# A change to a kernel

A Trainium2 kernel in raw Bass. Each change is traced through the code before it is run; then its result is given, and at the end why.

## The inputs

From the reference program:

~~~python
D_MODEL = 1024
BATCH = 1
SEQ = 256
DEPTH = 2
DEC_BATCH = 8
DEC_SEQ = 16
PAST_LEN = 256
CHUNK = 64
MIX_WIDTH = D_MODEL
CONV_CH = 512
CONV_K = 31
POOL_CH = MIX_WIDTH - CONV_CH
POOL_WINDOWS = (2, 4, 8, 16)
POOL_GROUPS = 4
POOL_GC = POOL_CH // POOL_GROUPS
POOL_HIST = 15
D_FF = 2816
N_EXPERTS = 8
TOP_K = 2
EXPERT_FF = 2816
N_DENSE = (DEPTH + 1) // 2
N_MOE = DEPTH // 2
EPS = 1e-6
kernel_name = 'hybrid_conv_pool_stream_step'
_drawn_inputs = setup_inputs
def setup_inputs(seed: int = 0) -> dict:
    key = jax.random.key(seed)
    ks = jax.random.split(key, 24)
    f32 = jnp.float32
    def nrm(k, shape, s):
        return s * jax.random.normal(k, shape, f32)
    return {
        'x_prompt': nrm(ks[0], (BATCH, SEQ, D_MODEL), 1.0),
        'x_sample': nrm(ks[1], (DEC_BATCH, DEC_SEQ, D_MODEL), 1.0),
        'state_conv': nrm(ks[2], (DEPTH, DEC_BATCH, CONV_K - 1, CONV_CH), 0.5),
        'state_pool': nrm(ks[3], (DEPTH, DEC_BATCH, POOL_HIST, POOL_CH), 1.0),
        'norm_mix': 1.0 + nrm(ks[4], (DEPTH, D_MODEL), 0.05),
        'w_in': nrm(ks[5], (DEPTH, D_MODEL, 2 * CONV_CH + POOL_CH), D_MODEL ** -0.5),
        'conv_w': nrm(ks[6], (DEPTH, CONV_K, CONV_CH), CONV_K ** -0.5),
        'conv_b': nrm(ks[7], (DEPTH, CONV_CH), 0.02),
        'conv_ln_g': 1.0 + nrm(ks[8], (DEPTH, CONV_CH), 0.05),
        'conv_ln_b': nrm(ks[9], (DEPTH, CONV_CH), 0.02),
        'pool_w': nrm(ks[10], (DEPTH, POOL_GROUPS, POOL_GC, POOL_GC), POOL_GC ** -0.5),
        'pool_scale': 1.0 + nrm(ks[11], (DEPTH, POOL_CH), 0.1),
        'w_out': nrm(ks[12], (DEPTH, MIX_WIDTH, D_MODEL), MIX_WIDTH ** -0.5),
        'norm_ffn': 1.0 + nrm(ks[13], (DEPTH, D_MODEL), 0.05),
        'dense_w_gate': nrm(ks[14], (N_DENSE, D_MODEL, D_FF), D_MODEL ** -0.5),
        'dense_w_up': nrm(ks[15], (N_DENSE, D_MODEL, D_FF), D_MODEL ** -0.5),
        'dense_w_down': nrm(ks[16], (N_DENSE, D_FF, D_MODEL), D_FF ** -0.5),
        'router_w': nrm(ks[17], (N_MOE, D_MODEL, N_EXPERTS), D_MODEL ** -0.5),
        'router_b': nrm(ks[18], (N_MOE, N_EXPERTS), 0.01),
        'moe_w_gate': nrm(ks[19], (N_MOE, N_EXPERTS, D_MODEL, EXPERT_FF), D_MODEL ** -0.5),
        'moe_w_up': nrm(ks[20], (N_MOE, N_EXPERTS, D_MODEL, EXPERT_FF), D_MODEL ** -0.5),
        'moe_w_down': nrm(ks[21], (N_MOE, N_EXPERTS, EXPERT_FF, D_MODEL), EXPERT_FF ** -0.5),
        'norm_final': 1.0 + nrm(ks[22], (D_MODEL,), 0.05),
    }
def setup_inputs(seed=0):
    import zlib
    import numpy as np
    out = dict(_drawn_inputs(seed))
    spreads = {}
    factors = {}
    for name, (base, spread) in spreads.items():
        noise = np.random.default_rng([zlib.crc32(name.encode()), seed]).standard_normal(out[name].shape)
        drawn = base * np.exp(spread * noise) if base else spread * noise
        out[name] = __import__('jax').numpy.asarray(drawn.astype(out[name].dtype))
    for name, factor in factors.items():
        out[name] = (out[name] * factor).astype(out[name].dtype)
    return out
~~~

## The kernel

This version passes the check below. Parts that the changes do not touch are left out, as marked.

~~~python
from contextlib import ExitStack
import numpy as np
import concourse.bass as bass
from concourse import mybir
F32 = mybir.dt.float32
F32R = mybir.dt.float32r
I32 = mybir.dt.int32
U32 = mybir.dt.uint32
ALU = mybir.AluOpType
ACT = mybir.ActivationFunctionType
AXX = mybir.AxisListType.X
P = 128
D = 1024
KD = D // P
SEQ = 256
NSEQ, DSEQ = 8, 16
TOK = SEQ + NSEQ * DSEQ
NTB = TOK // P
CH = 512
NCB = CH // P
TAPS = 31
CHIST = TAPS - 1
# ... lines 23 to 29 left out
TILE = 2048
CSEG = CHIST + DSEQ
CEXT = CHIST + SEQ + NSEQ * CSEG
PSEG = PHIST + DSEQ
PEXT = PHIST + SEQ + NSEQ * PSEG
WIN = TOK
C_CB, C_LG, C_LB, C_PS, C_NF, C_CW = 0, 8, 16, 24, 32, 40
NPRM = C_CW + LAYERS * TAPS * NCB
# ... lines 38 to 40 left out
A_BLK, B_BLK, P_BLK = [0, 1, 8, 9], [2, 3, 10, 11], [4, 5, 6, 7]
WOUT_TILES = [2, 3, 0, 1]
WOUT_SLOT = [0, 1, 4, 5]
STATES = [(True, 0, 4), (True, 4, 4), (True, 0, 0), (False, 0, 3), (False, 3, 3), (False, 6, 2), (False, 0, 0)]
NST, NPST = len(STATES), 3
ST_BANK = [5, 2, 5, 6, 7, 0, 1]
PST_BUF = [0, 1, 1]
Z_BANK = [6, 7, 0, 1]
TB_ORDER = [2, 0, 1]
# ... lines 50 to 56 stand in the diff
def state_stores(i):
# ... lines 58 to 64 stand in the diff
GEN_WOUT = [[1] * 4, [8, 8, 9, 8]]
GEN_DENSE = [2, 2, 1, 1, 2, 2]
DENSE_UNITS = NF * NTB
PAIRS = NE // 2
NX = 6
MOE_SLOT = [2, 3, 0, 1, 4, 5]
MOE_GEN = [9, 9, 8, 8, 10, 9]
MOE_ORDER = [(0, k) for k in ("g0", "g1", "u0", "u1")]
for _c in range(1, NX - 1):
    MOE_ORDER += [(_c, k) for k in ("g0", "g1", "u0", "u1")] + [(_c - 1, "d0"), (_c - 1, "d1")]
# ... lines 75 to 88 left out
def build(nc, a):
    ctx = ExitStack()
    with ctx:
        base = 16512
        at = {}
        def place(name, floats, dt=F32, offset=None, parts=P):
            o = at["next"] if offset is None else offset
            t = nc.alloc_sbuf_tensor_at(name, [parts, floats], dt, offset=base + o)
            if offset is None:
                at["next"] = (o + floats * 4 + 31) // 32 * 32
            at[name] = o
            return t
        def sem(name):
            return ctx.enter_context(nc.semaphore(name))
        at["next"] = 0
        raw = place("raw", 6 * TILE)
        w_hi = place("w_hi", 6 * TILE, F32R)
        w_lo = place("w_lo", 6 * TILE, F32R)
        x = place("x", NTB * D)
        a_hi = place("a_hi", KD * TOK, F32R)
        a_lo = place("a_lo", KD * TOK, F32R)
        e_floats = NCB * (CEXT + PEXT)
        ext = place("ext", e_floats)
        ident = place("ident", P)
        mean_w = place("mean_w", P)
        prm = place("prm", NPRM)
        rw = place("rw", KD * NE)
        cinv = place("cinv", 16)
        stat = place("stat", 12)
        mhalf = place("mhalf", 1)
        ssq = place("ssq", 2 * NTB)
        s0 = (at["next"] + 31) // 32 * 32
        hist = place("hist", 3 * CH, offset=s0)
        pool_w = place("pool_w", NCB * P, offset=s0)
        sgm = place("sgm", WIN, offset=s0 + 2048)
        win_a = place("win_a", 271, offset=s0 + 3584)
# ... lines 125 to 130 stand in the diff
        ft_hi = place("ft_hi", 2 * FT, F32R, offset=at["ext"] + D * 4)
        ft_lo = place("ft_lo", 2 * FT, F32R, offset=at["ext"] + D * 4 + 2048)
        silu = place("silu", FT, offset=s0 + 4096)
        act_b = place("act_b", FT, offset=s0 + 5120)
        assert base + s0 + 6144 <= 229344
        oh, ol = at["a_hi"], at["a_lo"]
        xt = place("xt", KD * TOK, offset=oh)
        xT_hi = [place(f"xT_hi{i}", D, F32R, offset=oh + 4096 * i) for i in range(2)]
        xT_lo = [place(f"xT_lo{i}", D, F32R, offset=ol + 4096 * i) for i in range(2)]
# ... lines 140 to 175 left out
        h = ext[:, 0:NTB * D]
        onehot = ext[:, NTB * D:NTB * D + NTB * P]
        iota = ext[:, NTB * D + NTB * P + D:NTB * D + NTB * P + D + P]
        gbc = ext[:, NTB * D + NTB * P:NTB * D + NTB * P + D]
        xbuf = ext[:, 0:D]
        ybuf = ext[:, D:2 * D]
        back = [ext[:, 2 * D:3 * D], xbuf]
        x_rows = nc.dram_tensor("x_rows", (NE * NTB * P, D), F32, kind="Internal").ap()
        y_rows = nc.dram_tensor("y_rows", (NE * P, D), F32, kind="Internal").ap()
        ps = ctx.enter_context(nc.psum_tensor("ps", [P, 8, 512], F32))
        def cext(c):
            return ext[:, c * CEXT:(c + 1) * CEXT]
        def pext(g):
            o = NCB * CEXT + g * PEXT
            return ext[:, o:o + PEXT]
        def c_sample(c, off, n):
            return cext(c)[:, CHIST + SEQ:].rearrange("p (s t) -> p s t", t=CSEG)[:, :, off:off + n]
        def p_sample(g, off, n):
# ... lines 194 to 209 stand in the diff
        def state_rows(i):
            pooled, _, n = STATES[i]
            rows, seg = (PHIST, PSEG) if pooled else (CHIST, CSEG)
            return rows + seg * max(n - 1, 0)
        def state_cols(i, c):
            pooled, s, n = STATES[i]
            e = pext(c) if pooled else cext(c)
            hist_n, seg = (PHIST, PSEG) if pooled else (CHIST, CSEG)
            o = SEQ if n == 0 else hist_n + SEQ + s * seg + DSEQ
            return e[:, o:o + state_rows(i)]
        S = {n: sem(n) for n in (
# ... lines 221 to 227 left out
            "conv_step conv_a_done diag_ready pe_conv_done y_ready "
            "y_turned ve_ready ln_rstd_ready shift_ready yn_ready yn_turned c_done c_hi c_lo "
            "poolw_loaded z_in z_done z_hi z_lo "
            "wout_used y_blk x_added "
# ... lines 232 to 243 left out
        def slot(t, i):
            return t[:, i * TILE:(i + 1) * TILE]
        def load(sp, s, uses, src, rows):
            if not isinstance(uses, int) or uses > 0:
                sp.wait_ge(lo_ready[s], uses)
            sp.dma_start(slot(raw, s).rearrange("p (k n) -> p k n", k=rows), src).then_inc(loaded[s], 16)
        def make_hi(act, s, uses):
            act.wait_ge(loaded[s], uses * 16 + 16)
            act.activation(slot(w_hi, s), slot(raw, s), ACT.Copy).then_inc(hi_ready[s], 1)
        def make_lo(dve, s, uses):
            dve.wait_ge(hi_ready[s], uses + 1)
            dve.tensor_tensor(slot(w_lo, s), slot(raw, s), slot(w_hi, s).bitcast(F32), ALU.subtract)\
# ... lines 256 to 258 left out
        def ht_view(t, tb, half):
            four = t[:, half * 4 * TOK:(half + 1) * 4 * TOK].rearrange("p (k t) -> p k t", t=TOK)
            return four[:, :, tb * P:(tb + 1) * P]
# ... lines 262 to 271 left out
        class Dense:
# ... lines 273 to 275 left out
            def at(self, k):
# ... lines 277 to 292 left out
        class Item:
# ... lines 294 to 298 left out
            def at(self, c, kind):
# ... lines 300 to 332 left out
        PRM_ROWS = [(c, a[name].rearrange("l (k p) -> (l k) p", p=P)) for c, name in (
            (C_CB, "conv_b"), (C_LG, "conv_ln_g"), (C_LB, "conv_ln_b"), (C_PS, "pool_scale"))]
# ... lines 335 to 340 left out
        def sp_tile(sp, f, kind, c, c_expr):
            load(sp, f.slot(kind, c), f.uses(kind, c), dense_src(kind, c_expr), 2 if kind == "d" else KD)
        def sp_expert_tile(sp, it, c, kind):
            k, i = it.at(c, kind), int(kind[1])
            s = MOE_SLOT[k % 6]
            sp.wait_ge(lo_ready[s], it.uses(k))
            if kind[0] == "x":
                both = slot(raw, s).rearrange("p (k m n) -> p k m n", k=4, m=2)
                sp.dma_start(both[:, :, 0], of_expert(gate_rows, it.e, i)[:, :, 5 * 512:]).then_inc(loaded[s], 16)
                sp.dma_start(both[:, :, 1], of_expert(up_rows, it.e, i)[:, :, 5 * 512:]).then_inc(loaded[s], 16)
            elif kind[0] == "d":
                sp.dma_start(slot(raw, s).rearrange("p (k n) -> p k n", k=2),
                             of_expert(down_rows, it.e, 2 * c + i)).then_inc(loaded[s], 16)
            else:
                rows = gate_rows if kind[0] == "g" else up_rows
                sp.dma_start(slot(raw, s).rearrange("p (k n) -> p k n", k=4),
                             of_expert(rows, it.e, i)[:, :, c * 512:(c + 1) * 512]).then_inc(loaded[s], 16)
        def sp_dense(sp, f):
            def tiles(g, l, shift, k):
                for kind, c in g.tiles(l):
                    if c + shift < NF:
                        sp_tile(sp, g, kind, c, k + c)
            for l in f.units_of(0, 3):
                tiles(f, l, 0, 0)
            with sp.Fori(0, 3) as k:
                for l in f.units_of(3, 2):
                    tiles(f.at(k), l, 0, 2 * k)
            for l in f.units_of(3, 2):
                tiles(f.at(3), l, 6, 6)
        def units_loop(eng, f, fn):
# ... lines 371 to 374 left out
            with eng.Fori(0, rounds) as k:
                for l in f.units_of(head, 2):
                    g = f.at(k)
                    g.step = 2 * k
                    fn(g, l, 0)
            for l in f.units_of(head, 2):
                fn(f.at(rounds), l, 2 * rounds)
        def wanted(kind, c, shift, end=NF):
            return c + shift < (end if kind == "d" else end + 1)
        MAIN = [Item(e, e, 0) for e in range(NE)]
        def fullest(eng):
            eng.wait_ge(S["cnt_ready"], 1)
            return eng.value_load(cnt_i[0:1, NE:NE + 1], min_val=0, max_val=TOK)
        def mixture(eng, item, before=None, after=None):
            largest = None
            for it in MAIN:
# ... lines 391 to 399 left out
        dense = Dense(0)
        def overflow(eng, body, largest, after):
# ... lines 402 to 405 left out
            with eng.If(largest > P):
                with eng.Fori(0, NE) as e:
                    n = eng.value_load(cnt_i[0:1, bass.ds(e, 1)], min_val=0, max_val=TOK)
# ... lines 409 to 415 left out
        def _(sp):
            def store(l, i):
                pooled, s0_, n = STATES[i]
                sp.wait_ge(S["st_copied"], NST * l + i + 1)
                rows, seg = (PHIST, PSEG) if pooled else (CHIST, CSEG)
# ... lines 421 to 423 left out
                src = stage_p[b] if pooled else stage_c[:, b * CH:(b + 1) * CH]
                done = f"stp_stored{b}" if pooled else "stc_stored"
                for j in range(max(n, 1)):
                    sp.dma_start(dst[s0_ + j], src[j * seg:j * seg + rows, :]).then_inc(S[done], 16)
            xp = a["x_prompt"][0].rearrange("(t p) d -> t p d", p=P)
            rows = [xp[0], xp[1], a["x_sample"].rearrange("s t d -> (s t) d")]
            for tb in TB_ORDER:
                sp.dma_start(x[:, tb * D:(tb + 1) * D], rows[tb]).then_inc(S[f"x_loaded{tb}"], 16)
                if tb == TB_ORDER[1]:
                    sp.dma_start(gbc, GAINS[0].to_broadcast([P, D])).then_inc(S["gain_loaded"], 16)
            for l in range(LAYERS):
                w = a["w_in"][l].rearrange("(k p) n -> p k n", p=P)
                for s, t in zip(WIN_SLOT[l], WIN_TILES):
                    if l == 0 and s == 0:
                        for m in range(2):
                            sp.dma_start(block_of(raw, 0, m), w[:, :, t * 256 + m * P:t * 256 + (m + 1) * P])\
                              .then_inc(loaded[0] if m else S["first_loaded"], 16)
                        for n in range(LAYERS):
                            sp.dma_start(prm_rows[0:TAPS * NCB, (1 + n) * P:(2 + n) * P],
                                         a["conv_w"][n].rearrange("j (c p) -> (j c) p", p=P))\
                              .then_inc(S["prm_loaded_sp"], 16)
                        continue
                    load(sp, s, GEN_WIN[l][s], w[:, :, t * 256:(t + 1) * 256], KD)
                w = a["w_out"][l].rearrange("(t k p) n -> t p k n", p=P, k=2)
                for s, t in enumerate(WOUT_TILES):
                    load(sp, WOUT_SLOT[s], GEN_WOUT[l][s], w[t], 2)
# ... lines 450 to 461 stand in the diff
                if it.done is None:
                    return
                sp.wait_ge(S["y_stored"], 16 * 2 * NTB)
                sp.wait_ge(S["x_turned"], 2 * it.n)
                sp.dma_start(xbuf, x_rows.rearrange("(b p) d -> b p d", p=P)[bass.ds(NTB * it.e + it.blk, 1)]
                             .rearrange("o p d -> (o p) d")).then_inc(S["x_again"], 16)
                for c, kind in MOE_ORDER:
                    sp_expert_tile(sp, it, c, kind)
            for e, c, kind in list(MOE_MAIN)[2:]:
                sp_expert_tile(sp, MAIN[e], c, kind)
            mixture(sp, item)
        def act_square(act, n, i):
# ... lines 474 to 476 left out
            elif n < 4:
                act.wait_ge(S["x_added"], 6 * (n - 1) + 2 * i + 2)
            act.activation(ext[:, tb * D:(tb + 1) * D], x[:, tb * D:(tb + 1) * D], ACT.Square,
# ... lines 480 to 521 left out
        def expert_hi(act, it, k):
# ... lines 523 to 526 left out
            act.activation(slot(w_hi, s), slot(raw, s), ACT.Copy).then_inc(hi_ready[s], 1)
        def expert_silu(act, it, c):
            act.wait_ge(S["tile_used"], it.used(it.at(c, "g1" if c < 5 else "x1")))
# ... lines 530 to 542 left out
        def expert_y(act, it):
            act.wait_ge(S["tile_used"], it.used(it.at(5, "d0")))
# ... lines 545 to 548 left out
        def expert_ye(act, it):
            for i in range(2):
                if i == 0:
                    act.wait_ge(S["ye_half"], it.n - LAST + 1)
                else:
                    act.wait_ge(S["tile_used"], it.used(it.at(5, "d0")))
                act.activation(ye_hi[i][:, :], ps[:, i, :], ACT.Copy).then_inc(S["ye_hi_ready"], 1)
        @block.scalar
        def _(act):
# ... lines 558 to 561 left out
            for l in range(LAYERS):
# ... lines 563 to 566 left out
                def first_hi(m):
                    act.wait_ge(loaded[0] if m else S["first_loaded"], 16)
                    act.activation(block_of(w_hi, 0, m), block_of(raw, 0, m), ACT.Copy)\
# ... lines 570 to 577 left out
                if l == 0:
                    make_hi(act, 1, GEN_WIN[l][1])
                    act.wait_ge(S["prm_turned"], 1)
                    act.activation(prm[:, :], ps[:, 6, 0:NPRM], ACT.Copy).then_inc(S["prm_ready"], 1)
# ... lines 582 to 584 left out
                for c in range(NCB):
                    act.wait_ge(S["hist_turned"], NCB * l + c + 1)
                    act.activation(c_sample(c, 0, CHIST), ps[:, 2 + c, 0:240].rearrange("p (s t) -> p s t", t=CHIST),
# ... lines 588 to 590 left out
                def sigmoid(c):
# ... lines 592 to 594 left out
                    act.activation(sgm[:, :], ps[:, WIN_BANK[B_BLK[c]], 0:TOK], ACT.Sigmoid)\
# ... lines 596 to 608 left out
                def diagonals(i, first, end):
                    c = 2 + i
                    for j in range(first, end):
                        col = C_CW + (l * TAPS + j) * NCB + c
                        act.activation(diag[i][:, j * P:(j + 1) * P], ident[:, :], ACT.Copy,
                                       scale=prm[:, col:col + 1]).then_inc(S["diag_ready"], 1)
# ... lines 615 to 617 left out
                for g in range(NCB):
                    bank = WIN_BANK[P_BLK[g]]
                    act.wait_ge(S["blk_done"], 12 * l + P_BLK[g] + 1)
                    act.activation(pext(g)[:, PHIST:PHIST + SEQ], ps[:, bank, 0:SEQ], ACT.Copy)\
                       .then_inc(S["p_done"], 1)
                    act.activation(p_sample(g, PHIST, DSEQ), streams(ps[:, bank, SEQ:TOK]), ACT.Copy)\
# ... lines 624 to 633 left out
                act.dma_start(pool_w[:, :].rearrange("p (g d) -> p g d", g=NCB),
                              a["pool_w"][l].rearrange("g c d -> c g d")).then_inc(S["poolw_loaded"], 16)
                def bias(c):
                    return prm[:, C_CB + 4 * l + c:C_CB + 4 * l + c + 1]
                def normalize(i):
                    tb = TB_ORDER[i]
                    act.wait_ge(S["shift_ready"], NTB * l + i + 1)
                    act.activation(y_all(i), ln_psum(i), ACT.Identity, scale=ln_rstd[:, tb:tb + 1],
                                   bias=ln_shift[:, tb:tb + 1]).then_inc(S["yn_ready"], 1)
                def gain_silu(i):
                    act.wait_ge(S["yn_turned"], NTB * l + i + 1)
                    for c in range(NCB):
                        ins = act.activation(y_sb(i, c), ps[:, LN_BANK[i], c * P:(c + 1) * P], ACT.Silu,
                                             scale=prm[:, C_LG + 4 * l + c:C_LG + 4 * l + c + 1],
                                             bias=prm[:, C_LB + 4 * l + c:C_LB + 4 * l + c + 1])
                    ins.then_inc(S["c_done"], 1)
                    act.wait_ge(S["c_done"], NTB * l + i + 1)
                    act.activation(ht_view(a_hi, TB_ORDER[i], 0), y_all(i), ACT.Copy).then_inc(S["c_hi"], 1)
                act.wait_ge(lo_ready[2], GEN_WIN[l][2] + 1)
                for i in range(NPST, NST):
                    rows, b = state_rows(i), i - NPST
                    act.wait_ge(S["st_turned"], NST * l + i + 1)
                    act.activation(stage_c[0:rows, b * CH:(b + 1) * CH], ps[0:rows, ST_BANK[i], 0:CH], ACT.Copy)\
                       .then_inc(S["st_copied"], 1)
                make_hi(act, WOUT_SLOT[2], GEN_WOUT[l][2])
# ... lines 659 to 666 stand in the diff
                    if g == 3:
                        normalize(0)
                    act.activation(a_hi[:, (4 + g) * TOK:(5 + g) * TOK], ps[:, Z_BANK[g], 0:TOK], ACT.Copy,
                                   scale=prm[:, C_PS + 4 * l + g:C_PS + 4 * l + g + 1]).then_inc(S["z_hi"], 1)
                gain_silu(0)
                for i in range(2):
                    if l == 0:
# ... lines 674 to 690 stand in the diff
                gain_silu(1)
                gain_silu(2)
                if l == 0:
                    act_hT(act, n + 1, 0)
                    act_square(act, n + 1, 1)
                    act_square(act, n + 1, 2)
                    act_hT(act, n + 1, 1)
                    act_hT(act, n + 1, 2)
                else:
                    act_xT(act, 0)
                    act.wait_ge(S["wout_used"], 3)
                    expert_hi(act, MAIN[0], 2)
                    expert_hi(act, MAIN[0], 3)
                    act_square(act, n + 1, 1)
# ... lines 705 to 707 left out
                if l == 0:
                    act.wait_ge(S["wout_used"], 2)
                    units_loop(act, dense, lambda f, l, shift: act_unit(act, f, l, shift))
                    act_silu(act, dense, DENSE_UNITS - 1)
                    act_ft(act, dense, DENSE_UNITS - 1)
            first = MAIN[0]
            act.wait_ge(S["y_blk"], NTB * LAYERS)
# ... lines 715 to 718 left out
            def item(it):
                def ahead(c, kind):
                    k = it.at(c, kind) + 6
# ... lines 722 to 727 left out
                for c in range(NX):
                    if c:
                        expert_ft(act, it, c - 1)
                    elif it.follows:
                        expert_ft(act, MAIN[it.n - 1], 5)
                    if c < 5:
                        ahead(c, "g0")
                        ahead(c, "g1")
# ... lines 736 to 745 left out
                    elif it.follows:
                        before = MAIN[it.n - 1]
                        expert_hi(act, it, before.at(5, "d0") + 6)
                        expert_y(act, before)
                    if c == 1 and it.done is None and it.n == 0:
                        act.wait_ge(S["lg_ready"], 1)
                        for tb in range(NTB):
                            act.activation(gate[:, tb * NE:(tb + 1) * NE], lg[:, tb * NE:(tb + 1) * NE], ACT.Exp,
                                           bias=rmax[:, NTB + tb:NTB + tb + 1]).then_inc(S["exp_done"], 1)
# ... lines 755 to 792 left out
        def _(dve):
# ... lines 794 to 798 left out
            def mean_square(n, i):
                tb = TB_ORDER[i]
                dve.wait_ge(S["ssq_done"], NTB * n + i + 1)
                dve.tensor_scalar(stat[:, 3 + tb:4 + tb], stat[:, tb:tb + 1], 1.0 / D, EPS, ALU.mult, ALU.add)\
                   .then_inc(S["ms_ready"], 1)
            def norm_row(n, i):
# ... lines 805 to 810 left out
                dve.scalar_tensor_tensor(out=h[:, tb * D:(tb + 1) * D], in0=x[:, tb * D:(tb + 1) * D],
                                         scalar=stat[:, 6 + tb:7 + tb], in1=gbc, op0=ALU.mult, op1=ALU.mult)\
# ... lines 813 to 819 left out
            def gated(l, c):
# ... lines 821 to 824 left out
                dve.tensor_tensor(cext(c)[:, CHIST:CHIST + SEQ], ps[:, bank, 0:SEQ], sgm[:, 0:SEQ], ALU.mult)
                dve.tensor_tensor(c_sample(c, CHIST, DSEQ), streams(ps[:, bank, SEQ:TOK]), streams(sgm[:, SEQ:TOK]),
                                  ALU.mult).then_inc(S["gated"], 1)
            steps = [0]
            turn = {}
            def conv(l, *jobs):
                for t in range(max(end - first for _, _, first, end in jobs)):
                    for c, sample, first, end in jobs:
                        j = first + t
# ... lines 834 to 847 stand in the diff
                        ins.then_inc(S["conv_step"], 1)
                        steps[0] += 1
                        turn[c, sample] = steps[0]
            def moments(l, i):
                tb = TB_ORDER[i]
                dve.wait_ge(S["y_turned"], NTB * l + i + 1)
                link(dve.bn_stats(out=bn[:, 6 * tb:6 * tb + 6], in_=ps[:, LN_BANK[i], :]))
                link(dve.bn_aggr(out=mean_var[:, 2 * tb:2 * tb + 2], in_=bn[:, 6 * tb:6 * tb + 6]))
                dve.tensor_scalar(ln_ve[:, tb:tb + 1], mean_var[:, 2 * tb + 1:2 * tb + 2], EPS, None, ALU.add)\
                   .then_inc(S["ve_ready"], 1)
            def shift(l, i):
                tb = TB_ORDER[i]
                dve.wait_ge(S["ln_rstd_ready"], NTB * l + i + 1)
                dve.tensor_scalar(ln_shift[:, tb:tb + 1], mean_var[:, 2 * tb:2 * tb + 1], ln_rstd[:, tb:tb + 1], -1.0,
                                  ALU.mult, ALU.mult).then_inc(S["shift_ready"], 1)
            def c_low(l, i):
                tb = TB_ORDER[i]
                dve.wait_ge(S["c_hi"], NTB * l + i + 1)
                dve.tensor_tensor(ht_view(a_lo, tb, 0), y_all(i), ht_view(a_hi, tb, 0).bitcast(F32), ALU.subtract)\
                   .then_inc(S["c_lo"], 1)
            def tile_lo(f, kind, c):
                make_lo(dve, f.slot(kind, c), f.uses(kind, c))
            def act_mul(f, l):
# ... lines 871 to 873 left out
                dve.tensor_tensor(act_b[:, :], ps[:, f.bank(l), FT:2 * FT], silu[:, :], ALU.mult)\
# ... lines 875 to 893 left out
            def expert_act(it, c):
                dve.wait_ge(S["m_silu_done"], it.chunk(c))
                dve.wait_ge(S["tile_used"], it.used(it.at(c, "u1" if c < 5 else "x1")))
                up = ps[:, 5 + 2 * (c % 2), :] if c < 5 else ps[:, 4 + 2 * (c % 2), 256:512]
                dve.tensor_tensor(fact[:, 0:it.width(c)], up, fact[:, 0:it.width(c)], ALU.mult)\
# ... lines 899 to 919 left out
            def add_back(j):
# ... lines 921 to 925 left out
                dve.scalar_tensor_tensor(out=o, in0=back[j % 2], scalar=gate2[:, NTB * r + PLACE[tb]:NTB * r + PLACE[tb] + 1], in1=o,
                                         op0=ALU.mult, op1=ALU.add).then_inc(S["x_added"], 1)
            def add_expert(it):
                dve.wait_ge(S["x_added"], 6 * (it.n - LAST) + 24)
                for i in range(6):
# ... lines 931 to 933 left out
                    dve.scalar_tensor_tensor(out=o, in0=ps[:, 2 + i, :],
                                             scalar=gate[:, bass.ds(it.e + PLACE[tb] * NE, 1)], in1=o,
                                             op0=ALU.mult, op1=ALU.add).then_inc(S["x_added"], 1)
            def add_y(tb, bank):
                for dh in range(2):
                    o = x[:, tb * D + dh * 512:tb * D + dh * 512 + 512]
                    dve.tensor_tensor(o, o, ps[:, bank + dh, :], ALU.add).then_inc(S["x_added"], 1)
            dve.memset(mean_w[:, :], 1.0 / CH).then_inc(S["mean_w_ready"], 1)
            dve.memset(mhalf[:, :], -0.5).then_inc(S["mhalf_ready"], 1)
            for l in range(LAYERS):
                n = 2 * l
                if l == 0:
                    def first_lo(m):
                        dve.wait_ge(hi_ready[0] if m else S["first_hi"], 1)
                        dve.tensor_tensor(block_of(w_lo, 0, m), block_of(raw, 0, m), block_of(w_hi, 0, m).bitcast(F32),
# ... lines 949 to 964 left out
                else:
                    def add(i):
                        dve.wait_ge(S["down_done"], DENSE_UNITS - NTB + i + 1)
                        add_y(TB_ORDER[i], OUT_BANK[TB_ORDER[i]])
                    def add_down(i, dh):
# ... lines 970 to 974 left out
                        dve.tensor_tensor(o, o, ps[:, OUT_BANK[TB_ORDER[i]] + dh, :], ALU.add)\
                           .then_inc(S["x_added"], 1)
                    add(0)
                    ft_low(dense, DENSE_UNITS - 1)
# ... lines 979 to 999 left out
                dve.wait_ge(S["hist_ready"], 2 * NCB * (l + 1))
                conv(l, (0, True, 0, TAPS), (1, True, 0, TAPS), (0, False, 0, TAPS))
                dve.wait_ge(S["conv_step"], steps[0])
# ... lines 1003 to 1016 left out
                for g in range(NCB):
                    dve.wait_ge(S["z_hi"], 4 * l + g + 1)
                    o = (4 + g) * TOK
                    dve.scalar_tensor_tensor(out=a_lo[:, o:o + TOK], in0=ps[:, Z_BANK[g], 0:TOK],
                                             scalar=prm[:, C_PS + 4 * l + g:C_PS + 4 * l + g + 1],
                                             in1=a_hi[:, o:o + TOK].bitcast(F32), op0=ALU.mult,
# ... lines 1023 to 1028 left out
                def add(i):
                    dve.wait_ge(S["y_blk"], NTB * l + i + 1)
                    add_y(TB_ORDER[i], Y_BANK[TB_ORDER[i]])
                def early_lo(i):
                    if i == 0:
                        dve.wait_ge(S["pe_conv_done"], 2 * l + 2)
                    if l == 0:
                        tile_lo(dense, "gu"[i], 0)
                    else:
                        expert_lo(MAIN[0], i)
                n = 2 * l + 1
                add(0)
# ... lines 1041 to 1049 left out
                if l:
                    dve.wait_ge(S["rw_loaded"], 16)
                    g = prm[:, C_NF:C_NF + KD].unsqueeze(2).to_broadcast([P, KD, NE])
                    dve.tensor_tensor(rw[:, :].rearrange("p (k e) -> p k e", e=NE),
                                      rw_raw[:, :].rearrange("p (k e) -> p k e", e=NE), g, ALU.mult)\
                       .then_inc(S["rw_ready"], 1)
                early_lo(1)
                if l == 0:
                    dve_hT(n, 0)
                    add(1)
                    mean_square(n, 1)
                    norm_row(n, 1)
                    add(2)
# ... lines 1063 to 1066 left out
                    units_loop(dve, dense, dve_unit)
                    act_mul(dense, DENSE_UNITS - 1)
            def add_half(dh):
                o = x[:, TB_ORDER[2] * D + dh * 512:TB_ORDER[2] * D + dh * 512 + 512]
                dve.tensor_tensor(o, o, ps[:, Y_BANK[TB_ORDER[2]] + dh, :], ALU.add).then_inc(S["x_added"], 1)
            def route(place, i):
# ... lines 1073 to 1078 left out
                link(dve.scalar_tensor_tensor(out=own, in0=ps[:, LOGIT_BANK[i], 0:NE],
                                              scalar=stat[:, 6 + tb:7 + tb], in1=rb[:, :], op0=ALU.mult, op1=ALU.add))
# ... lines 1081 to 1084 left out
                link(dve.tensor_tensor(pair, pair, side[:, :], ALU.mult))
                link(dve.tensor_reduce(rank[:, i * NE:(i + 1) * NE],
                                       pair.rearrange("p (e j) -> p e j", j=2 * NE), AXX, ALU.add))
                dve.tensor_scalar(mask[:, i * NE:(i + 1) * NE], rank[:, i * NE:(i + 1) * NE], 2.0, None,
                                  ALU.is_lt).then_inc(S["mask_ready"], 1)
            def first_onehot(i):
                tb = TB_ORDER[i]
                return dve.tensor_scalar(onehot[:, tb * P:(tb + 1) * P], iota, post[:, i * NE:i * NE + 1],
                                         mask[:, i * NE:i * NE + 1], ALU.is_equal, ALU.mult)
            expert_lo(MAIN[0], 2)
            add(1)
# ... lines 1096 to 1099 left out
            expert_lo(MAIN[0], 3)
# ... lines 1101 to 1106 left out
            link(dve.tensor_scalar(post[:, 0:2 * NE], ps[:, 0, 0:2 * NE], float(CH), None, ALU.mult))
            first_onehot(0)
            first_onehot(1).then_inc(S["onehot_early"], 1)
            dve.wait_ge(S["y_blk"], NTB * LAYERS)
# ... lines 1111 to 1117 left out
            link(dve.tensor_scalar(post[:, 2 * NE:3 * NE], ps[:, 1, 0:NE], float(CH), None, ALU.mult))
            first_onehot(2).then_inc(S["onehot_ready"], 1)
            link(dve.tensor_scalar(cnt_f[:, 0:NE], ps[:, 1, NE:2 * NE], float(CH), None, ALU.mult))
            link(dve.tensor_reduce(cnt_f[:, NE:NE + 1], cnt_f[:, 0:NE], AXX, ALU.max))
            dve.tensor_copy(cnt_i[:, :], cnt_f[:, :]).then_inc(S["cnt_ready"], 1)
            link(dve.scalar_tensor_tensor(out=post[:, :], in0=post[:, :], scalar=1.0, in1=mask[:, 0:NTB * NE],
                                          op0=ALU.add, op1=ALU.mult))
# ... lines 1125 to 1129 left out
            dve.tensor_scalar(rmax[:, NTB:2 * NTB], rmax[:, 0:NTB], -1.0, None, ALU.mult).then_inc(S["lg_ready"], 1)
# ... lines 1131 to 1133 left out
            dve.tensor_tensor(xrow[:, :], posb[:, 0:n], e384[:, :], ALU.add)
            link(dve.tensor_tensor(yrow[:, :], posb[:, 0:n], e128[:, :], ALU.add))
            link(dve.scalar_tensor_tensor(out=yrow[:, :], in0=posb[:, 0:n], scalar=float(P), in1=yrow[:, :],
                                          op0=ALU.is_lt, op1=ALU.mult))
            for r in range(2):
                dve.scalar_tensor_tensor(out=picked[:, r * n:(r + 1) * n], in0=rank[:, :], scalar=float(r),
                                         in1=xrow[:, :], op0=ALU.is_equal, op1=ALU.mult)
                ins = dve.scalar_tensor_tensor(out=picked[:, (2 + r) * n:(3 + r) * n], in0=rank[:, :], scalar=float(r),
                                               in1=yrow[:, :], op0=ALU.is_equal, op1=ALU.mult)
            link(ins)
            link(dve.tensor_reduce(dest_f[:, :], picked[:, :].rearrange("p (t e) -> p t e", e=NE), AXX, ALU.add))
            link(dve.tensor_scalar(dest_f[:, 2 * NTB:], dest_f[:, 2 * NTB:], float(LAST * P), None, ALU.add))
            dve.tensor_copy(dest[:, :], dest_f[:, :]).then_inc(S["dest_ready"], 1)
            expert_lo(MAIN[0], 4)
            expert_lo(MAIN[0], 5)
            def gates():
                dve.wait_ge(S["exp_done"], NTB)
                link(dve.tensor_tensor(gate[:, :], gate[:, :], mask[:, 0:NTB * NE], ALU.mult))
                link(dve.tensor_reduce(rsum[:, 0:NTB], gate[:, :].rearrange("p (t e) -> p t e", e=NE), AXX, ALU.add))
                link(dve.reciprocal(rsum[:, NTB:2 * NTB], rsum[:, 0:NTB]))
                for tb in range(NTB):
                    ins = dve.tensor_scalar(gate[:, tb * NE:(tb + 1) * NE], gate[:, tb * NE:(tb + 1) * NE],
                                            rsum[:, NTB + tb:NTB + tb + 1], None, ALU.mult)
                link(ins)
                for r in range(2):
                    ins = dve.scalar_tensor_tensor(out=picked[:, r * n:(r + 1) * n], in0=rank[:, :], scalar=float(r),
                                                   in1=gate[:, :], op0=ALU.is_equal, op1=ALU.mult)
# ... lines 1161 to 1220 left out
            def norm_halves(n):
                for i in range(2 * NTB):
# ... lines 1223 to 1226 left out
                    dve.scalar_tensor_tensor(out=h[:, o:o + 512], in0=x[:, o:o + 512], scalar=stat[:, 6 + tb:7 + tb],
                                             in1=gbc[:, dh * 512:(dh + 1) * 512], op0=ALU.mult, op1=ALU.mult)\
# ... lines 1229 to 1241 left out
        def _(pe):
# ... lines 1243 to 1250 left out
            def blk(ap, i, width=TOK):
# ... lines 1252 to 1260 left out
            def logits(i, halves=(0, 1)):
                tb = TB_ORDER[i]
                for k in [k for k in range(KD) if k // 4 in halves]:
# ... lines 1264 to 1268 left out
                    o = (4 * xt_home(i, k // 4) + k % 4) * TOK + tb * P
# ... lines 1270 to 1273 left out
            def keep_warm(n, bank, s):
                for _ in range(n):
                    pe.matmul(ps[:, bank, :], w_hi[:, s * TILE:s * TILE + P], w_hi[:, s * TILE:s * TILE + 512],
# ... lines 1277 to 1281 left out
            def unit_gu(f, l, between=None):
                c, i = divmod(l, NTB)
                tb = TB_ORDER[i]
                if i == 0:
                    for kind in "gu":
# ... lines 1287 to 1291 left out
                def moving(w, k):
                    return w[:, s * TILE:(s + 2) * TILE].rearrange("p (g k n) -> p g k n", g=2, k=KD)[:, :, k, :]
                for k in range(KD):
                    if between and k == 3:
                        between()
                    o = k * TOK + tb * P
# ... lines 1298 to 1305 left out
            def unit_down(f, l, shift, halves=False):
# ... lines 1307 to 1317 left out
                for i, dh in order:
                    o = b * FT + i * P
                    m = s * TILE + i * D + dh * 512
# ... lines 1321 to 1333 left out
            def expert_in(it, c, kind):
                k, half = it.at(c, kind), int(kind[1])
# ... lines 1336 to 1338 left out
                for q in range(4):
                    o, m = (4 * half + q) * P, s * TILE + q * 512
# ... lines 1341 to 1349 left out
            def expert_out(it, c, kind):
                k, half = it.at(c, kind), int(kind[1])
# ... lines 1352 to 1359 left out
                for q, dh in steps:
                    o = (2 * half + q) * P
                    m = s * TILE + q * D + dh * 512
# ... lines 1363 to 1378 left out
            def pe_item(it):
# ... lines 1380 to 1385 left out
                for c in range(NX):
                    if c < 5:
                        expert_in(it, c, "g0")
# ... lines 1389 to 1392 left out
                        elif it.follows:
                            expert_turn(MAIN[it.n - 1], 5)
                        expert_in(it, c, "g1")
# ... lines 1396 to 1406 left out
                    elif it.follows:
                        expert_out(MAIN[it.n - 1], 5, "d0")
# ... lines 1409 to 1456 left out
            for l in range(LAYERS):
# ... lines 1458 to 1462 left out
                for i in range(NTB):
# ... lines 1464 to 1466 left out
                    elif i < 2:
# ... lines 1468 to 1470 left out
                def turn_prm():
# ... lines 1472 to 1475 left out
                    for i in range(LAYERS):
                        n = TAPS * NCB
# ... lines 1478 to 1480 left out
                def states(i):
                    for c in range(NCB):
# ... lines 1483 to 1485 left out
                for j in range(12):
# ... lines 1487 to 1489 left out
                    elif m == 0 or j == 1:
# ... lines 1491 to 1497 left out
                    for k in range(KD):
                        if j == 0 and k % 4 == 0:
                            pe.wait_ge(S["hT_lo"], 12 * l + (3 + l if k < 4 else 6))
                        o = s * TILE + k * 256 + m * P
                        ins = product(pe, ps[:, WIN_BANK[j], 0:TOK], w_hi[:, o:o + P], w_lo[:, o:o + P],
# ... lines 1503 to 1506 left out
                    if j == 1:
# ... lines 1508 to 1512 left out
                        for c in range(NCB):
# ... lines 1514 to 1517 left out
                    if j == 8:
                        pe.wait_ge(S["p_done"], 8 * (l + 1))
                        pe.wait_ge(S["hist_ready"], 2 * NCB * (l + 1))
# ... lines 1521 to 1524 left out
                        states(2)
                pe.wait_ge(S["st_copied"], NST * l + NPST)
                def conv_samples(i):
                    c = 2 + i
                    pe.wait_ge(S["gated"], 4 * l + c + 1)
                    for j in range(TAPS):
                        pe.wait_ge(S["diag_ready"], (2 * l + i) * TAPS + j + 1)
                        ins = pe.matmul(streams(ps[:, 3, c * P:(c + 1) * P]), diag[i][:, j * P:(j + 1) * P],
# ... lines 1533 to 1539 stand in the diff
                def turn_back(i):
                    pe.wait_ge(S["yn_ready"], NTB * l + i + 1)
                    for c in range(NCB):
                        ins = pe.transpose(ps[:, LN_BANK[i], c * P:(c + 1) * P], y_sb(i, c), ident[:, :])
                    ins.then_inc(S["yn_turned"], 1)
                def w_out(i, part, tiles=(0, 1), halves=(0, 1)):
                    tb = TB_ORDER[i]
                    for s in tiles:
                        s += 2 * part
                        pe.wait_ge(lo_ready[WOUT_SLOT[s]], GEN_WOUT[l][s] + 1)
                        for q in range(2):
                            e = 2 * WOUT_TILES[s] + q
                            for dh in halves:
                                o, m = e * TOK + tb * P, WOUT_SLOT[s] * TILE + q * D + dh * 512
# ... lines 1554 to 1557 left out
                pe.wait_ge(S["hist_ready"], 2 * NCB * (l + 1))
# ... lines 1559 to 1565 left out
                def mix(g):
                    pe.wait_ge(S["st_copied"], NST * l + NPST + g + 1)
                    pe.wait_ge(S["z_in"], 4 * l + g + 1)
                    pe.matmul(ps[:, Z_BANK[g], 0:SEQ], pool_w[:, g * P:(g + 1) * P],
                              pext(g)[:, PHIST:PHIST + SEQ], start=True, stop=True)
                    pe.matmul(streams(ps[:, Z_BANK[g], SEQ:TOK]), pool_w[:, g * P:(g + 1) * P],
                              p_sample(g, PHIST, DSEQ), start=True, stop=True).then_inc(S["z_done"], 1)
                def warm_mixers(n):
                    w = w_hi[:, WOUT_SLOT[0] * TILE:WOUT_SLOT[0] * TILE + 256]
# ... lines 1575 to 1585 left out
                for g in range(NCB):
# ... lines 1587 to 1589 left out
                pe.wait_ge(S["c_lo"], NTB * l + 1)
                w_out(0, 1).then_inc(S["y_blk"], 1)
# ... lines 1592 to 1597 left out
                if l == 0:
                    pe_hT(2 * l + 1, 0)
                    pe.wait_ge(S["c_lo"], NTB * l + 2)
                    w_out(1, 1).then_inc(S["y_blk"], 1)
                else:
                    pe_xT(0)
                    pe.wait_ge(S["c_lo"], NTB * l + 2)
# ... lines 1605 to 1607 left out
                    w_out(1, 1, (1,)).then_inc(S["y_blk"], 1)
                    pe.wait_ge(S["c_lo"], NTB * l + 3)
# ... lines 1610 to 1616 left out
                    w_out(2, 1, (1,), (1,)).then_inc(S["y_blk"], 1)
# ... lines 1618 to 1624 left out
                if l == 0:
                    pe.wait_ge(S["c_lo"], NTB * l + 3)
                    w_out(2, 1).then_inc(S["y_blk"], 1)
                    pe.wait_ge(S["y_blk"], NTB * (l + 1))
# ... lines 1629 to 1636 left out
                    units_loop(pe, dense, dense_unit)
                    unit_turn(dense, DENSE_UNITS - 1)
                    unit_down(dense, DENSE_UNITS - 2, 0, True)
                    unit_down(dense, DENSE_UNITS - 1, 0, True)
# ... lines 1641 to 1643 left out
        def _(pool):
# ... lines 1645 to 1649 left out
            def rsqrt(out, src, width, ready, n, done):
                pool.wait_ge(S[ready], n)
                pool.tensor_tensor(out, src, mhalf[:, 0:1].to_broadcast([P, width]), ALU.pow).then_inc(S[done], 1)
# ... lines 1653 to 1670 left out
            for l in range(LAYERS):
# ... lines 1672 to 1679 left out
                pool.memset(ext[:, 0:NCB * CEXT].rearrange("p (c t) -> p c t", t=CEXT)[:, :, 0:CHIST], 0.0)\
                    .then_inc(S["ext_zeroed"], 1)
                pool.memset(ext[:, NCB * CEXT:].rearrange("p (c t) -> p c t", t=PEXT)[:, :, 0:PHIST], 0.0)\
# ... lines 1683 to 1689 left out
                pool.wait_ge(S["hist_ready"], 2 * NCB * (l + 1))
# ... lines 1691 to 1693 left out
                for g in range(NCB):
                    w = 2 << g
                    for prompt in (True, False):
                        if prompt:
                            e = pext(g)[:, 0:PHIST + SEQ]
                            bufs = [win_a[:, 0:271], win_b[:, 0:271]]
                            sl = lambda ap, lo, hi: ap[:, lo:hi]
                            n = PHIST + SEQ
                        else:
                            e = pext(g)[:, PHIST + SEQ:].rearrange("p (s t) -> p s t", t=PSEG)
# ... lines 1704 to 1706 left out
                        src, k = e, 1
                        for step in range(g + 1):
                            dst = bufs[step % 2]
                            link(pool.tensor_tensor(sl(dst, 2 * k - 1, n), sl(src, 2 * k - 1, n),
                                                    sl(src, k - 1, n - k), ALU.add))
                            src, k = dst, 2 * k
                        m = bufs[(g + 1) % 2]
                        link(pool.tensor_scalar(sl(m, PHIST, n), sl(src, PHIST, n), 1.0 / w, None, ALU.mult))
                        if prompt:
                            link(pool.tensor_tensor(m[:, PHIST:PHIST + w - 1], src[:, PHIST:PHIST + w - 1],
                                                    cinv[:, 0:w - 1], ALU.mult))
# ... lines 1718 to 1727 left out
                pool.wait_ge(S["c_lo"], NTB * l + 1)
# ... lines 1729 to 1791 left out
_OUTS = [("y_prompt", (1, SEQ, D)), ("y_sample", (NSEQ, DSEQ, D)), ("new_conv_prompt", (LAYERS, 1, CHIST, CH)),
         ("new_pool_prompt", (LAYERS, 1, PHIST, CH)), ("new_conv_sample", (LAYERS, NSEQ, CHIST, CH)),
# ... lines 1794 to 1823 left out
~~~

## The check

Each version is built for the chip and then run in the instruction-level simulator with its race detector on. The run must end, and the outputs must be finite and agree with the reference within bounds. A version can fail by a data race, a semaphore race, a deadlock, NaN or inf, wrong values, a read of memory that it has not written, or a refusal by the build. The simulator fills memory that was never written with NaN and refuses most reads of bytes that still belong to an earlier tile. The race detector takes semaphore waits and drains, with what follows from them, as order. Queue order serves between TensorE's matmuls and transposes, except in the row-tile case below; on another engine it does not order a compute instruction's write after an earlier compute instruction's read, whatever the distance. It also counts as data races, when nothing orders them, two engines on one PSUM bank and 32-partition quadrant, reads included; two matmuls from different row tiles of one tiling mode into one bank and quadrant; and two Pool instructions in which different Q7 cores both read or both write the same 16 partitions, the cores being counted from each operand's start partition. A wait on an engine's compute instruction covers its earlier compute instructions. Most reads of SBUF or PSUM bytes last written under another tensor's name are refused, padding included.

## Change 1, to the kernel above

~~~diff
--- before.py
+++ after.py
@@ -50,7 +50,6 @@
 OUT_BANK = [2, 4, 0]
 Y_BANK = [6, 4, 0]
 LN_BANK = [3, 2, 3]
-LN_ROWS = 1024
 LOGIT_ORDER = [0, 1, 2]
 LOGIT_BANK = [0, 6, 7]
 PLACE = [TB_ORDER.index(tb) for tb in range(NTB)]
@@ -58,7 +57,6 @@
     return max(STATES[i][2], 1)
 CST_STORES = sum(max(n, 1) for pooled, _, n in STATES if not pooled)
 CONV_STEPS = 2 * TAPS + NCB * TAPS
-PAIR_STEPS = CONV_STEPS - 4
 def pst_stores(b):
     return sum(state_stores(i) for i in range(NPST) if PST_BUF[i] == b)
 GEN_WIN = [[0] * 6, [7, 7, 7, 7, 8, 7]]
@@ -125,6 +123,7 @@
         win_b = place("win_b", 271, offset=s0 + 4704)
         stage_p = [place("stage_p0", CH, offset=s0 + 3584), place("stage_p1", CH, offset=s0)]
         stage_c = place("stage_c", 4 * CH, offset=at["raw"] + 2 * TILE * 4)
+        acc = place("acc", NCB * TOK, offset=at["raw"] + 3 * TILE * 4)
         prm_rows = place("prm_rows", 3 * P, offset=at["w_lo"] + 5 * TILE * 4)
         diag = [place("diag2", 32 * P, offset=at["w_hi"] + 2 * TILE * 4),
                 place("diag3", 32 * P, offset=at["w_lo"] + 2 * TILE * 4)]
@@ -194,16 +193,16 @@
             return pext(g)[:, PHIST + SEQ:].rearrange("p (s t) -> p s t", t=PSEG)[:, :, off:off + n]
         def streams(ap):
             return ap.rearrange("p (s t) -> p s t", t=DSEQ)
+        def acc_sample(c):
+            return acc[:, c * P:(c + 1) * P]
+        def acc_prompt(c):
+            return acc[:, NCB * P + c * SEQ:NCB * P + (c + 1) * SEQ]
         def y_sb(i, c):
-            if i == 0:
-                return cext(c)[:, CHIST + SEQ:CHIST + SEQ + P]
-            o = LN_ROWS + c * SEQ + (i - 1) * P
-            return ext[:, o:o + P]
+            return acc_sample(c) if i == 0 else acc_prompt(c)[:, (i - 1) * P:i * P]
         def y_all(i):
             if i == 0:
-                four = ext[:, 0:NCB * CEXT].rearrange("p (c t) -> p c t", t=CEXT)
-                return four[:, :, CHIST + SEQ:CHIST + SEQ + P]
-            four = ext[:, LN_ROWS:LN_ROWS + NCB * SEQ].rearrange("p (c t) -> p c t", t=SEQ)
+                return acc[:, 0:NCB * P].rearrange("p (c t) -> p c t", t=P)
+            four = acc[:, NCB * P:].rearrange("p (c t) -> p c t", t=SEQ)
             return four[:, :, (i - 1) * P:i * P]
         def ln_psum(i):
             return ps[:, LN_BANK[i], :].rearrange("p (c t) -> p c t", t=P)
@@ -450,12 +449,13 @@
                 for i in range(NST):
                     store(l, i)
                 sp.wait_ge(S["stc_stored"], 16 * CST_STORES * (l + 1))
-                if l == 0:
-                    for kind in "gu":
-                        sp_tile(sp, dense, kind, 0, 0)
-                else:
-                    for kind in ("g0", "g1"):
-                        sp_expert_tile(sp, MAIN[0], 0, kind)
+                for i in range(2):
+                    if i:
+                        sp.wait_ge(S["c_lo"], NTB * (l + 1))
+                    if l == 0:
+                        sp_tile(sp, dense, "gu"[i], 0, 0)
+                    else:
+                        sp_expert_tile(sp, MAIN[0], 0, f"g{i}")
                 if l == 0:
                     sp_dense(sp, dense)
             def item(it):
@@ -659,8 +659,8 @@
                 make_hi(act, WOUT_SLOT[3], GEN_WOUT[l][3])
                 act.wait_ge(S["conv_a_done"], l + 1)
                 act.wait_ge(S["pe_conv_done"], 2 * l + 2)
-                for c in range(NCB):
-                    ins = act.activation(y_sb(0, c), ps[:, 3, c * P:(c + 1) * P], ACT.Identity, bias=bias(c))
+                for c in range(2, NCB):
+                    ins = act.activation(acc_sample(c), ps[:, 3, c * P:(c + 1) * P], ACT.Identity, bias=bias(c))
                 ins.then_inc(S["y_ready"], 1)
                 for g in range(NCB):
                     act.wait_ge(S["z_done"], 4 * l + g + 1)
@@ -674,17 +674,6 @@
                         act_ffn_tile(act, dense, "gu"[i], 0)
                     else:
                         expert_hi(act, MAIN[0], i)
-                act.wait_ge(S["y_blk"], NTB * l + 1)
-                act.activation(ext[:, LN_ROWS:LN_ROWS + SEQ], ps[:, 4, 0:SEQ], ACT.Identity, bias=bias(0))
-                def prompt_y(c):
-                    o = LN_ROWS + c * SEQ
-                    src = ps[:, 5, 0:SEQ] if c == 3 else ps[:, 2, (c - 1) * SEQ:c * SEQ]
-                    return act.activation(ext[:, o:o + SEQ], src, ACT.Identity, bias=bias(c))
-                act.wait_ge(S["conv_step"], CONV_STEPS * l + PAIR_STEPS)
-                prompt_y(1)
-                prompt_y(2)
-                act.wait_ge(S["conv_step"], CONV_STEPS * (l + 1))
-                prompt_y(3).then_inc(S["y_ready"], 1)
                 act_square(act, n + 1, 0)
                 normalize(1)
                 normalize(2)
@@ -834,14 +823,14 @@
                         if j >= end:
                             continue
                         if sample:
-                            o, src = streams(ps[:, 3, c * P:(c + 1) * P]), c_sample(c, j, DSEQ)
+                            o, src = streams(acc_sample(c)), c_sample(c, j, DSEQ)
                         else:
-                            o = (ps[:, 4, 0:SEQ], ps[:, 2, 0:SEQ], ps[:, 2, SEQ:2 * SEQ], ps[:, 5, 0:SEQ])[c]
-                            src = cext(c)[:, j:j + SEQ]
+                            o, src = acc_prompt(c), cext(c)[:, j:j + SEQ]
                         col = C_CW + (l * TAPS + j) * NCB + c
                         w = prm[:, col:col + 1]
                         if j == 0:
-                            ins = dve.tensor_scalar(o, src, w, None, ALU.mult)
+                            ins = dve.tensor_scalar(o, src, w, prm[:, C_CB + 4 * l + c:C_CB + 4 * l + c + 1],
+                                                    ALU.mult, ALU.add)
                         else:
                             dve.wait_ge(S["conv_step"], turn[c, sample])
                             ins = dve.scalar_tensor_tensor(out=o, in0=src, scalar=w, in1=o, op0=ALU.mult, op1=ALU.add)
@@ -1533,7 +1522,10 @@
                                         c_sample(c, j, DSEQ), start=j == 0, stop=j == TAPS - 1)
                     ins.then_inc(S["pe_conv_done"], 1)
                 def turn_y(i):
-                    pe.wait_ge(S["y_ready"], 2 * l + min(i, 1) + 1)
+                    if i == 0:
+                        pe.wait_ge(S["y_ready"], l + 1)
+                    elif i == 1:
+                        pe.wait_ge(S["conv_step"], CONV_STEPS * (l + 1))
                     for c in range(NCB):
                         ins = pe.transpose(ps[:, LN_BANK[i], c * P:(c + 1) * P], y_sb(i, c), ident[:, :])
                     ins.then_inc(S["y_turned"], 1)
~~~

### Trace

1. The diff, hunk by hunk.
   - Constants: `LN_ROWS` and `PAIR_STEPS` go.
   - Placement: `acc` is new, `NCB * TOK` floats at `raw + 3 * TILE * 4`.
   - Views: `acc_sample` and `acc_prompt` are new. `y_sb` and `y_all` now view `acc` instead of `ext`.
   - SP: the two first FFN tiles are issued in a loop, and the second sits behind `c_lo >= NTB * (l + 1)`.
   - ACT: the sample copy covers c = 2, 3 only and writes `acc_sample(c)`.
   - ACT: the `prompt_y` block goes, with its waits on `y_blk` and `conv_step` and its `y_ready` increment.
   - DVE: `conv` accumulates in `acc` rather than PSUM banks 2 to 5, with the bias in tap 0.
   - PE: `turn_y` waits on `y_ready >= l + 1` for i = 0, and on `conv_step` for i = 1.

2. Space. `acc` takes 4 × 384 × 4 = 6144 bytes, and a raw slot is 2048 × 4 = 8192 bytes, so it lies inside raw slot 3. `stage_c` fills slot 2 exactly (4 × 512 × 4 = 8192). `WOUT_SLOT = [0, 1, 4, 5]` leaves slots 2 and 3 of `raw` alone. No growth, no overlap with `stage_c`.

3. Extent of the views. `acc_sample(3)` ends at float 512. `acc_prompt(3)` starts at 512 + 768 = 1280 and ends at 1536. `y_all(2)` takes columns 128 to 255 of each 256. The shapes [P, 4, 128] match `ln_psum` and `ht_view`.

4. Tap 0: `dve.tensor_scalar(o, src, w, prm[...], ALU.mult, ALU.add)`. Both scalars are [P, 1] fp32 columns of `prm`, and the Trainium skill's Vector engine page asks two such scalars to share a dtype. Input and output are SBUF. Tap 0 writes every float that taps 1 to 30 read back; the later taps wait on `turn[c, sample]`. c = 2, 3 samples come from ACT with `bias=bias(c)`. Each channel block gets its bias once.

5. Are the counts right? Steps per layer: 2 sample blocks × 31 plus 4 prompt blocks × 31 = 186, and `CONV_STEPS = 2 * 31 + 4 * 31 = 186`. `turn_y(1)` waits for 186, then 372. `y_ready` now rises once per layer, and `turn_y(0)` waits for 1, then 2. These agree. The c = 0, 1 samples reach PE through `conv_a_done`, which ACT waits on before its `y_ready` increment; the line that raises it is left out.

6. Does DVE's write of `acc` follow its own read of raw slot 3 in `make_lo`? Queue order does not settle this for DVE. A chain through PE (lo_ready, matmul, `blk_done`) and `gated` could, but which tile sits in slot 3 and the waits inside `gated` are left out. The printed lines leave it undecided.

7. What went with the removed ACT waits? `act_square(act, n + 1, 0)` writes `ext[:, 2048:3072]`, which covers part of `cext(3)` (1962 to 2616), read by DVE's prompt convolution. It keeps `x_added >= 6 * (n - 1) + 2 * i + 2`, which rises in DVE's `add(0)`. A wait on an engine's compute instruction covers its earlier compute instructions, so convolutions issued before `add(0)` are covered. The call for the remaining jobs is in left-out lines, so this closes only if it precedes `add(0)`.

8. The new SP wait. Per layer SP issues tile i = 0, then `sp.wait_ge(S["c_lo"], NTB * (l + 1))`, then tile i = 1. For l = 0 the wait is for 3. What raises `c_lo`? `c_low(l, i)` on DVE, one per i, after `dve.wait_ge(S["c_hi"], NTB * l + i + 1)`. The value 3 needs `c_low(0, 2)`, thus `c_hi >= 3`. `c_hi` is raised by the last line of ACT's `gain_silu(i)`, so the third increment is `gain_silu(2)`.

9. Where does ACT use tile i = 1? After the change its order is: the `z_hi` loop with `normalize(0)`; `gain_silu(0)`; `for i in range(2):` with `act_ffn_tile(act, dense, "gu"[i], 0)` for l = 0; then `act_square(act, n + 1, 0)`, `normalize(1)`, `normalize(2)`, `gain_silu(1)`, `gain_silu(2)`. The loop stands before the last two gains and the diff does not move it.

10. Does ACT block there? First trip: tile "g" is issued by SP before the `c_lo` wait, once `stc_stored` has arrived. ACT turns it to `w_hi` and goes on. Second trip: tile "u" of chunk 0. The body of `act_ffn_tile` is left out, but the high part of a tile is a copy of `raw`, and the printed `make_hi` begins with `act.wait_ge(loaded[s], uses * 16 + 16)`. That `loaded` increment belongs to the DMA that SP has not issued. ACT stands at this wait.

11. Following the cycle by hand at l = 0. SP waits for `c_lo` = 3. DVE can finish `c_low(0, 0)`, since `gain_silu(0)` ran, so `c_lo` is 1. `c_hi` stays at 1, because `gain_silu(1)` comes after the tile copy on ACT. ACT waits for `loaded` of tile "u". SP will not issue it. SP waits on DVE, DVE on ACT, ACT on SP.

12. Can any other line open it? DVE's `early_lo(1)` needs `hi_ready` of the same tile from ACT, so it also stands. No printed line elsewhere raises `c_lo` or `c_hi`, and their waits all count three per layer. SP's queue holds the tile behind the wait and no other engine loads it. Were the ACT copy not to wait for `loaded`, it would race with the DMA; the passing kernel needs that wait. At l = 1 the same shape returns with `expert_hi(MAIN[0], 1)` and `c_lo` = 6, but l = 0 already stops.

13. Weighing. The wait protects `acc` in slot 3 from the tile load, and its aim is sound. Yet it asks for an ACT result that ACT issues only after consuming the very tile held back. This cycle is met on every schedule in layer 0. The questions of steps 6 and 7 are only possible and rest on left-out lines. The forecast is a hang in layer 0, with SP, ACT and DVE waiting on each other.

Verdict before the run: it deadlocks (chance of passing: 4 in 100).

### Result

The version deadlocked.

~~~text
DeadlockException: Deadlock detected!
simulate(): machine quiescent with 58 timeline(s) still parked — deadlock:
  core 0 I-1351: parked on SemWait { wait: SyncWait { sync_type: semaphore, id: 222, ant_name: Some("loaded3"), wait_mode: sem_ge_imm, wait_value: Some(32), wait_reg: None }, receive_overhead_ns: 8 }
  core 0 I-13940: parked on SemWait { wait: SyncWait { sync_type: semaphore, id: 118, ant_name: Some("ms_ready"), wait_mode: sem_ge_imm, wait_value: Some(4), wait_reg: None }, receive_overhead_ns: 35 }
[cut]
~~~

## Trying a fix

Steps 8 to 11 found it. `loaded3` at 32 is the ACT wait for tile "u" (uses 1), which SP holds behind `c_lo` = 3. `ms_ready` at 4 is likely Pool's norm wait, starved because ACT never reaches `act_square(act, n + 1, 0)`. The message is cut there.

~~~diff
--- before.py
+++ after.py
@@ -670,9 +670,10 @@
                                    scale=prm[:, C_PS + 4 * l + g:C_PS + 4 * l + g + 1]).then_inc(S["z_hi"], 1)
                 gain_silu(0)
-                for i in range(2):
+                def first_tile(i):
                     if l == 0:
                         act_ffn_tile(act, dense, "gu"[i], 0)
                     else:
                         expert_hi(act, MAIN[0], i)
+                first_tile(0)
                 act_square(act, n + 1, 0)
                 normalize(1)
@@ -680,4 +681,5 @@
                 gain_silu(1)
                 gain_silu(2)
+                first_tile(1)
                 if l == 0:
                     act_hT(act, n + 1, 0)
~~~

ACT now issues `gain_silu(2)` before it waits for slot 3. In layer 0 DVE's `c_low(0, 2)` must precede `early_lo(1)`, because the printed run from there to `add(2)` needs `c_lo` = 3. The cycle is thus open, and SP's wait still guards `acc`. Counts and space stay. The risks are the left-out layer 1 order and a race from steps 6 or 7 that the hang hid. A pass is more likely than not. Chance of passing: 76 in 100.

The patched version passed the check.

The run confirms that the cycle is open in both layers, though the patched version was not run on a chip. The patch cures the fault: SP keeps its `c_lo` wait, which guards `acc` in raw slot 3. The patch gives up no overlap that change 1 allowed: SP's wait already keeps the second tile from being loaded, and so turned, before the last `c_low` of the layer. The two moved calls, one per layer, were not tested apart.

## Why change 1 failed

The deciding rule comes from the code: an in-order instruction stream cannot pass a wait whose increment depends on that stream's later instructions. Before the change, SP issued both tiles with no `c_lo` wait between them, as `acc` did not lie in slot 3. A chip would hang too (not run): the Trainium skill's page on debugging hangs lists an unsatisfiable set of semaphore waits as a cause.

The trace in hindsight. The verdict was right. Steps 8 to 11 decided it, and they hold. Step 10 rested on the left-out `act_ffn_tile` body, and the deadlock bore it out. Step 12 placed DVE at `early_lo(1)`. The printed lines put it earlier: `add(2)` needs the third `y_blk`, which needs `c_lo` at 3, and only `dve_hT`, `add(1)`, `mean_square` and `norm_row` stand between, so the third `c_low` comes before `early_lo(1)`. The cycle is the same. The doubts of step 6 (writes of `acc` after the earlier read of raw slot 3) and step 7 (`act_square` over `cext(3)`) were not settled by the deadlock. The patched version keeps both and passes, so the race detector objects to neither.

To carry over. When a wait is put before a tile load to protect a reused buffer, trace its increment back through every instruction it depends on, on every engine. Check that none of them stands, in its own stream, behind a wait for the load being held back. Here DVE raises `c_lo`, but it is ACT, one link further back, that waits for the tile too early.
